# A change to a kernel

A Trainium2 kernel in raw Bass. Each change is traced through the code before it is run; then its result is given, and at the end why.

## The inputs

From the reference program:

~~~python
D_MODEL = 1024
BATCH = 1
SEQ = 512
DEPTH = 1
DEC_BATCH = 1
DEC_SEQ = 64
PAST_LEN = 512
CHUNK = 64
HEAD_DIM = 64
A_HEADS = 8
A_KV_HEADS = 2
A_GROUP = A_HEADS // A_KV_HEADS
WINDOW = 128
WIN_CHUNKS = WINDOW // CHUNK
B_HEADS = 4
D_FF = 2816
ROPE_THETA = 10000.0
RMS_EPS = 1e-6
Q_BLOCK = 128
A_Q_COLS = A_HEADS * HEAD_DIM
A_KV_COLS = A_KV_HEADS * HEAD_DIM
B_QK_COLS = 2 * B_HEADS * HEAD_DIM
B_V_COLS = B_HEADS * 2 * HEAD_DIM
IN_COLS = A_Q_COLS + 2 * A_KV_COLS + 2 * B_QK_COLS + B_V_COLS
MIX_WIDTH = A_Q_COLS + B_V_COLS
SCALE = HEAD_DIM ** -0.5
NEG = -1e30
kernel_name = "hybrid_swa_sink_diff_attn_macaron_step"
~~~

The reference program's inputs, by name, type and shape:

~~~text
x_prompt: float32 [1, 512, 1024]
x_sample: float32 [1, 64, 1024]
cache_a_k: float32 [1, 1, 128, 2, 64]
cache_a_v: float32 [1, 1, 128, 2, 64]
cache_b_k: float32 [1, 1, 512, 8, 64]
cache_b_v: float32 [1, 1, 512, 4, 128]
ffn1_norm: float32 [1, 1024]
ffn1_w_gate: float32 [1, 1024, 2816]
ffn1_w_up: float32 [1, 1024, 2816]
ffn1_w_down: float32 [1, 2816, 1024]
mix_norm: float32 [1, 1024]
w_in: float32 [1, 1024, 2304]
attn_sinks: float32 [1, 8]
lambda_q1: float32 [1, 64]
lambda_k1: float32 [1, 64]
lambda_q2: float32 [1, 64]
lambda_k2: float32 [1, 64]
subln_norm: float32 [1, 128]
w_out: float32 [1, 1024, 1024]
ffn2_norm: float32 [1, 1024]
ffn2_w_gate: float32 [1, 1024, 2816]
ffn2_w_up: float32 [1, 1024, 2816]
ffn2_w_down: float32 [1, 2816, 1024]
final_norm: float32 [1024]
~~~

## The kernel

This version passes the check below. Parts that the changes do not touch are left out, as marked.

~~~python
import concourse.bass as bass
import numpy as np
from concourse import mybir
from contextlib import ExitStack
FP32 = mybir.dt.float32
FP32R = mybir.dt.float32r
ALU = mybir.AluOpType
ACT = mybir.ActivationFunctionType
AX = mybir.AxisListType
P = 128
D_MODEL, D_FF = 1024, 2816
SEQ, DEC = 512, 64
TOK = SEQ + DEC
HALF = TOK // 2
HALF_TILES = -(-HALF // 128)
CHUNK, HEAD = 64, 64
PAST, A_PAST = 512, 128
# ... lines 18 to 21 left out
TAIL_FROM = 2 * PAIRED
TAIL = KF - TAIL_FROM
KH = KD // 2
PAIRS = 4
B_HEADS = 4
SEQ_TILES = SEQ // P
# ... lines 28 to 33 stand in the diff
RAW_WIDTH = 4608
PART = KH * P
PARTS = 7
H_TILES = PAIRED // 2 * PARTS // 2
X_AT = H_TILES - KD
EPS = 1e-6
NEG = -1e30
SCALE = HEAD ** -0.5
LAM_INIT = 0.2
BANK = 512
TILES = ["ka", "qa0", "qa1", "qa2", "qa3"] + [f"{n}b{h}" for h in range(B_HEADS) for n in "kq"]
# ... lines 45 to 66 left out
DOWN_SPLIT = 4
# ... lines 68 to 76 left out
    at = [0, 0, 0]
    run, landed = [None, 0, []], [0] * (RAW_SLOTS + BIG_SLOTS)
    def place(key, n_groups, n_units):
        kind = {"st": "big", "sd": "big", "dn": "dn"}.get(key[0], "small")
# ... lines 81 to 130 left out
B11, B21, B22, Q5, Q7, Q6, Q4 = 4, 5, 6, 0, 1, 2, 3
# ... lines 132 to 141 left out
    kind = key[0]
    if kind == "gu":
        return (SPLIT_LAST, SPLIT_Z, SPLIT_X)[(2 * key[2] + key[3]) % 3]
    if kind in ("oa", "ob") or kind == "qk" and key[1] >= FIRST_TILES:
# ... lines 146 to 148 left out
    kind = key[0]
    if kind == "gu":
        _, ffn, f, part = key
# ... lines 152 to 196 left out
        kind, t, _ = units[n]
# ... lines 198 to 209 left out
    for at, n in enumerate(scored):
        kind, head, i = units[n]
        parts = 2 if kind == "A" else 1
        for part in range(parts):
# ... lines 214 to 282 left out
    kind, _, i = UNITS[n]
    return kind[1:] == "s" or (kind == "A" and i == 1 and part == 1) or (kind == "B" and i == SEQ_TILES - 1)
def hybrid_step(nc, a, o):
    stack = ExitStack()
    with stack:
# ... lines 288 to 298 left out
        ident = sb("ident", [P, P])
        r_col = sb("r_col", [P, 2, 8])
# ... lines 301 to 320 left out
                    comb_flat[:, 4 * PART:4 * PART + (TAIL - DOWN_SPLIT) * P])
        with ExitStack() as att_mem:
            def am(name, shape, dt=FP32):
                return sb(name, shape, dt, att_mem)
            u_hi = am("u_hi", [P, KD, TOK], FP32R)
            u_lo = am("u_lo", [P, KD, TOK], FP32R)
# ... lines 327 to 333 stand in the diff
            q_a = am("q_a", [P, 2, SEQ])
            q_b = am("q_b", [P, 2, SEQ])
            probs_t = am("probs_t", [P, 2, BANK])
            o_b = am("o_b", [P, 2, TOK_TILES, P])
            neg_sink = am("neg_sink", [P, 20])
            sq_o = am("sq_o", [P, TOK_TILES, P])
# ... lines 340 to 346 stand in the diff
            st = am("st", [P, 2, 8, 4])
            ss_o = am("ss_o", [P, 7, 2, 8])
            inv_sum = am("inv_sum", [P, 2, TOK_TILES, 2])
            lam = am("lam", [P, 27])
            mix_lo = am("mix_lo", [P, KD, TOK], FP32R)
        turned, rope_x = ssq, sq
# ... lines 353 to 355 left out
        lvec = small[:, 21:21 + 4 * HEAD].rearrange("p (n d) -> p n d", n=4)
        acc = stack.enter_context(nc.psum_tensor("acc", [P, 8, BANK], FP32))
# ... lines 358 to 365 left out
        cache_in = sem("cache_in")
# ... lines 367 to 411 left out
        zeroed = sem("zeroed")
# ... lines 413 to 421 left out
        probs_t_ready = sem("probs_t_ready")
# ... lines 423 to 429 left out
        ob_turned = sem("ob_turned")
        mixhi_ready = sem("mixhi_ready")
        mix_ready = sem("mix_ready")
        kv_stored = sem("kv_stored")
        k_stored = [sem(f"k_stored{h}") for h in range(B_HEADS)]
# ... lines 435 to 444 left out
        T_BANK, O_BANK = 6, 7
        OUT_BANK = (2, 0, 4, 6, 0, 2, 4, 6)
        V_BANK = [2, 3, 0, 4, 5]
# ... lines 448 to 459 left out
        def width(p):
# ... lines 461 to 468 left out
        def raw_of(ffn, p):
            key, n = period_key(ffn, p), width(p)
# ... lines 471 to 473 left out
        def down_cols(t, d, part):
            first, last = ((0, DOWN_SPLIT), (DOWN_SPLIT, TAIL))[part]
            if d == KD - 2:
                return slots_of(t)[:, first:last, PART - P:PART]
            return t[:, first * P:last * P].rearrange("p (s n) -> p s n", n=P)
# ... lines 479 to 488 left out
        DOWN_BANK = (3, 7)
        def wait_up_free(engine, ffn, f):
            if f % 2:
                engine.wait_ge(h_ready, h_count(ffn, "B", f))
            else:
                engine.wait_ge(h_full, KF * ffn + f + 1)
        def part_cols(n):
            return slice(n * PART, (n + 1) * PART)
        def tile_bank(b):
            return T_BANK if b == 1 else 0
        def tile_users(b):
            name = TILES[b]
# ... lines 501 to 506 stand in the diff
        order_at = {n: i for i, n in enumerate(bank_order)}
        score_at = {n: i for i, n in enumerate(score_order)}
        probs_count = {n: i + 1 + sum(UNITS[x][0] == "A" for x in score_order[:i + 1]) for i, n in enumerate(score_order)}
        leaves = [ROUNDS[e[1]][0] for e in EVENTS if e[0] == "O" and leaves_after(*ROUNDS[e[1]])]
        pieces = [n for e, n in ((e[0], ROUNDS[e[1]][0] if e[0] == "O" else e[1]) for e in EVENTS
                                 if e[0] == "L" or e[0] == "O" and leaves_after(*ROUNDS[e[1]]))
                  if e == "L" or UNITS[n][0][0] == "A"]
        mix_count = {n: i + 1 for i, n in enumerate(pieces)}
        copy_count = {n: i + 1 for i, n in enumerate(n for n in leaves if UNITS[n][0][0] == "B")}
        def wait_outputs_left(pe, n):
            if UNITS[n][0][0] == "A":
# ... lines 518 to 533 left out
        def _(sp):
            def load_block(key, src, width):
                if ROOM[key]:
                    sp.wait_ge(split_ready, ROOM[key])
                sp.dma_start(raw[:, raw_at(key):raw_at(key) + width], src).then_inc(raw_in[LANDING[key][0]], 16)
# ... lines 539 to 549 left out
            def load_ffn(ffn):
# ... lines 551 to 558 left out
                for p in range(N_PERIODS):
# ... lines 560 to 563 left out
                    load_block(period_key(ffn, p), period_weights(ffn, p)[:, 0:3 * width(p)], 3 * width(p))
# ... lines 565 to 575 left out
            sp.dma_start(ident[:], a["ident"]).then_inc(ident_in, 16)
            load_ffn(0)
            def load_first(key):
                if key[0] == "v":
                    load_block(key, a["w_v"][key[1]], V_K * V_HALF)
# ... lines 581 to 585 left out
            sp.dma_start(trig[:], a["trig"]).then_inc(consts_in, 16)
            sp.dma_start(small[:], a["small"]).then_inc(consts_in, 16)
            for key in FIRST_BLOCKS[3:]:
                load_first(key)
            for b in range(len(TILES)):
                if b >= FIRST_TILES:
# ... lines 592 to 598 stand in the diff
                if b == 6:
                    sp.wait_ge(rope_done, 1)
                    sp.wait_ge(v_out, 2 * TOK_TILES)
# ... lines 602 to 612 stand in the diff
                    sp.dma_start(o["bk_p"][h], k_b[:, h % 2, :]).then_inc(k_stored[h], 16)
            for i in range(2 * KH):
                load_block((("oa", "ob")[i // KH], i % KH), a["w_out"][i], KD * P)
                if i == 2:
                    sp.wait_ge(rope_done, len(TILES))
                    h = B_HEADS - 1
# ... lines 619 to 621 left out
            for t in range(2):
                tok = slice(t * HALF, (t + 1) * HALF)
# ... lines 624 to 630 left out
            sp.wait_ge(kv_stored, KV_STORES)
            sp.wait_ge(bs_stored, 16)
            for h in range(B_HEADS):
                sp.wait_ge(k_stored[h], 16)
        @block.tensor
        def _(pe):
            def block_ready(key):
                pe.wait_ge(split_ready, GROUP[key] + 1)
            def feature_products(bank, base, k_in_block, hi, lo, k, first, last, token_halves=(0, 1)):
# ... lines 640 to 646 left out
            def token_sums(norm, bank):
                pe.wait_ge(ssq_added, KD * (norm + 1))
                for tt in range(TOK_TILES):
                    n_tok = P if tt < SEQ_TILES else DEC
# ... lines 651 to 696 left out
            def period_products(ffn, p):
                key = period_key(ffn, p)
                group, snaps = GROUP[key], 4 * (N_PERIODS * ffn + p)
                for n, (banks, c, slot) in enumerate(PRODUCTS):
# ... lines 701 to 704 left out
                    for k in range(k_tiles(p)):
                        if p == 0:
                            pe.wait_ge(c_ready, KH * ffn + k + 1)
                        elif key[0] == "sd" and key[3] == 0:
                            f = PAIRED * key[2] + 2 * k + 1
                            if f == KF - 1:
                                if n in (P1, P5):
                                    pe.wait_ge(h_ready, h_count(ffn, *(("E", f - 1) if n == P1 else ("A", f))))
                            elif n == P1:
                                pe.wait_ge(h_ready, max(h_count(ffn, "A", f), h_count(ffn, "B", f)))
# ... lines 715 to 735 left out
            def wait_down(ffn, d, k):
# ... lines 737 to 739 left out
                if d == KD - 2:
                    pe.wait_ge(h_ready, h_count(ffn, *(("A", KF - 5), ("A", KF - 5), ("A", KF - 3), ("A", KF - 3),
# ... lines 742 to 773 left out
            def final_sums(t):
# ... lines 775 to 778 left out
                for tt in range(HALF_TILES):
                    n_tok = min(P, HALF - tt * P)
# ... lines 781 to 797 left out
            def tile_step(b, k):
                if k == 0:
# ... lines 800 to 802 left out
                    elif b == 2:
                        pe.wait_ge(v_out, TOK_TILES + V_BANK.index(0) + 1)
# ... lines 805 to 821 left out
            for c in range(2):
                for kc in range(2):
                    key = ("v", 2 * c + kc)
                    block_ready(key)
                    for tt in range(TOK_TILES):
                        n_tok = P if tt < SEQ_TILES else DEC
                        if kc == 0:
                            if c == 1:
                                pe.wait_ge(v_out, tt + 1)
# ... lines 831 to 845 left out
            def scores(n):
# ... lines 847 to 851 left out
                if n == 0:
                    pe.wait_ge(v_out, 2 * TOK_TILES)
                if kind in ("As", "Bs"):
                    pe.wait_ge(cache_in, 64)
                if kind == "A":
                    for e in range(2):
                        rows = slice(HEAD * e, HEAD * e + HEAD)
                        for qi in range(2):
                            tile = 2 * i + qi
                            first = max(tile - 1, 0)
                            m = nc.tensor.matmul(
                                acc[:, bank + e, 256 * qi + (P if tile == 0 else 0):256 * (qi + 1)],
                                q_a[rows, t % 2, tile * P:(tile + 1) * P], k_a[rows, first * P:(tile + 1) * P],
                                start=True, stop=True)
                elif kind == "As":
                    m = nc.tensor.matmul(acc[:, bank, 0:A_PAST + DEC], q_diag[:, TILES.index(f"qa{t}") % 2, :],
                                         k_all_a[:], start=True, stop=True)
                elif kind == "B":
                    for e in range(2):
                        rows = slice(HEAD * e, HEAD * e + HEAD)
                        m = nc.tensor.matmul(acc[:, bank + e, 0:(i + 1) * P], q_b[rows, t % 2, i * P:(i + 1) * P],
                                             k_b[rows, t % 2, 0:(i + 1) * P], start=True, stop=True)
# ... lines 874 to 878 left out
            def transposes(r):
                n, part = ROUNDS[r]
                kind, t, i = UNITS[n]
                pe.wait_ge(probs_ready, probs_count[n] - (1 if kind == "A" and part == 0 else 0))
                if r == 0:
                    pe.wait_ge(x_out, 2)
                if r:
                    pe.wait_ge(probs_t_ready, r)
                pr = probs[:, score_at[n] % 2, :]
                if kind == "A":
                    for s in range(1 if i == 0 else 0, 4):
                        m = nc.tensor.transpose(acc[:, T_BANK, s * P:(s + 1) * P],
# ... lines 891 to 905 stand in the diff
                kind, t, i = UNITS[n]
                pe.wait_ge(probs_t_ready, r + 1)
                pt = probs_t[:, r % 2, :]
# ... lines 909 to 939 stand in the diff
                wait_scores_banks(pe, n)
                pe.wait_ge(ob_ready, h + 1)
# ... lines 942 to 949 stand in the diff
                if k % KH == 0:
                    if p or k:
                        pe.wait_ge(oa_added, 2 * p + k // KH)
                    else:
                        pe.wait_ge(x_out, len(TILES))
                if p == 0 and k < KH:
# ... lines 956 to 962 left out
            def ob_step(d, k):
                bank = OUT_BANK[d]
                if k == 0:
# ... lines 966 to 971 left out
                    elif d == 3:
                        pe.wait_ge(probs_t_ready, len(ROUNDS))
# ... lines 974 to 1009 left out
        def _(act):
            def hi_cols(cols, src, key, n_used):
# ... lines 1012 to 1014 left out
                nc.scalar.activation(cols, src, ACT.Copy).then_inc(hi_ready, 1)
            def hi_block(key):
                base, width = split_base(key), block_width(key)
# ... lines 1018 to 1022 left out
            def hi_loaded_sums(ffn, p):
# ... lines 1024 to 1026 left out
                nc.scalar.activation(parts_of(w_hi, P5, P7 - P5, p), loaded_of(ffn, p), ACT.Copy).then_inc(hi_ready, 1)
            def hi_sums(ffn, p):
                act.wait_ge(sum_ready, 2 * (N_PERIODS * ffn + p) + 2)
                act.wait_ge(block_used, former_used(ffn, p, P3))
                nc.scalar.activation(parts_of(w_hi, P6, P3 - P6, p), w_sum[:, :, 0:width(p)], ACT.Copy).then_inc(hi_ready, 1)
# ... lines 1032 to 1037 left out
            def hi_down(ffn, d, part):
                act.wait_ge(down_in, 32 * (2 * ffn + d - (KD - 2) + 1))
                act.wait_ge(block_used, UNIT[("st", ffn, KF - 1)] + ((DOWN_SPLIT, TAIL)[part] if d == KD - 2 else PARTS))
                nc.scalar.activation(down_cols(down_halves(d)[0], d, part), down_src(part), ACT.Copy).then_inc(hi_ready, 1)
# ... lines 1042 to 1045 left out
            def rms(norm, bank):
                act.wait_ge(sum_done, norm + 1)
                nc.scalar.activation(r_col[:, 0, 0:SEQ_TILES], acc[:, bank, 0:SEQ_TILES], ACT.Sqrt,
                                     scale=1.0 / D_MODEL, bias=eps[:, 0:1])
                nc.scalar.activation(r_col[0:DEC, 0, SEQ_TILES:TOK_TILES], acc[0:DEC, bank, SEQ_TILES:TOK_TILES],
                                     ACT.Sqrt, scale=1.0 / D_MODEL, bias=eps[0:DEC, 0:1]).then_inc(rms_done, 1)
            def row_of_roots(norm, bank):
                act.wait_ge(spread, norm + 1)
                nc.scalar.activation(rrow[:, :].rearrange("p (t n) -> p t n", t=2), acc[:, bank:bank + 2, 0:HALF],
                                     ACT.Copy).then_inc(r_ready, 1)
            def u_hi_part(norm, d):
                nc.scalar.activation((u_hi[:, d, :] if norm == 1 else h_hi[:, X_AT + d, :]), res[:, d, :], ACT.Copy,
                                     scale=gains[:, norm, d:d + 1]).then_inc(uhi_ready, 1)
# ... lines 1059 to 1073 left out
            def pair_hi_b(ffn_no, f):
# ... lines 1075 to 1080 left out
                nc.scalar.activation(pair_hi[:, at:at + 2, :], side[:, 6:8, :], ACT.Copy).then_inc(hhi_ready, 1)
            def pair_hi_a(ffn_no, f):
                act.wait_ge(q_ready, KF // 2 * ffn_no + f // 2 + 1)
                at, n = pair_slot(f, Q5), a_parts(f)
                nc.scalar.activation(pair_hi[:, at:at + n, :], side[:, 0:n, :], ACT.Copy).then_inc(hhi_ready, 1)
            def pair_hi_e(ffn_no, f):
                act.wait_ge(h_full, KF * ffn_no + f + 1)
                at = pair_slot(f, B11)
                nc.scalar.activation(pair_hi[:, at:at + 2, :], side[:, 4:6, :], ACT.Copy).then_inc(hhi_ready, 1)
            def comb_hi(ffn_no, j):
# ... lines 1091 to 1093 left out
                nc.scalar.activation(c_hi[:, j, 1:PARTS, :], b[:, 2:PARTS + 1, :], ACT.Copy).then_inc(chi_ready, 1)
            def plain_gate_up(ffn_no, f):
# ... lines 1096 to 1098 left out
                if f + 1 < PLAIN:
# ... lines 1100 to 1107 left out
                    if ffn_no and f == 0:
                        act.wait_ge(k_stored[B_HEADS - 1], 16)
# ... lines 1110 to 1123 left out
            def snap(to, ffn_no, p, n):
# ... lines 1125 to 1127 left out
                scale = (1.0 if key[0] == "st" else 0.5) * (-1.0 if n in (P5, P7) else 1.0)
                nc.scalar.activation(to, acc[:, PRODUCTS[n][0][side_of(p)], 0:HALF], ACT.Copy,
                                     scale=scale).then_inc(snapped, 1)
            def take_c21(ffn_no, p):
# ... lines 1132 to 1134 left out
                nc.scalar.activation(up[:, 0:HALF], acc[:, A_BANK[side_of(p)], 0:HALF], ACT.Copy,
                                     scale=-1.0).then_inc(c21_out, 1)
# ... lines 1137 to 1230 left out
            def next_square(ffn_no, i):
                norm = 2 * ffn_no + 1
                wait_finished(ffn_no, i)
                if i < 2:
                    act.wait_ge(h_ready, h_count(ffn_no, "A", KF - 1))
# ... lines 1236 to 1258 left out
            for c in range(2):
                for kc in range(2):
# ... lines 1261 to 1267 left out
                    if kc == 1:
                        for tt in range(TOK_TILES):
                            n_tok = P if tt < SEQ_TILES else DEC
                            if tt < TOK_TILES - 1:
                                act.wait_ge(v_done, (TOK_TILES - 1) * c + tt + 1)
                            else:
# ... lines 1274 to 1281 stand in the diff
                sl = score_at[n]
                par = sl % 2
                act.wait_ge(max_ready, sl + 1)
                if sl >= 2:
                    act.wait_ge(turned_done, last_round[score_order[sl - 2]] + 1)
                bank = pair(n)
                pr = probs[:, par, :]
                if kind == "A":
                    nc.scalar.activation(st[:, par, 3, :], st[:, par, 2, :], ACT.Exp)
                    for s in range(4):
                        m = nc.scalar.activation(pr[:, 256 * s:256 * (s + 1)],
                                                 acc[:, bank + s // 2, 256 * (s % 2):256 * (s % 2 + 1)], ACT.Exp,
                                                 scale=SCALE, bias=st[:, par, 1, s:s + 1],
                                                 accum_out=st[:, par, 4, s:s + 1])
                elif kind == "As":
                    nc.scalar.activation(st[:, par, 3, 0:1], st[:, par, 2, 0:1], ACT.Exp)
                    m = nc.scalar.activation(pr[:, 0:A_PAST + DEC], acc[:, bank, 0:A_PAST + DEC], ACT.Exp,
                                             scale=SCALE, bias=st[:, par, 1, 0:1], accum_out=st[:, par, 4, 0:1])
                elif kind == "B":
                    for e in range(2):
                        m = nc.scalar.activation(pr[:, BANK * e:BANK * e + (i + 1) * P], acc[:, bank + e, 0:(i + 1) * P],
                                                 ACT.Exp, scale=SCALE, bias=st[:, par, 1, e:e + 1],
                                                 accum_out=st[:, par, 4, e:e + 1])
                else:
                    m = nc.scalar.activation(pr[:, 0:TOK].rearrange("p (c n) -> p c n", c=2),
                                             acc[:, bank:bank + 2, 0:HALF], ACT.Exp,
                                             scale=SCALE, bias=st[:, par, 1, 0:1], accum_out=st[:, par, 4, 0:1])
                m.then_inc(exp_done, 1)
            def copy_turned(r):
                n, part = ROUNDS[r]
                kind, t, i = UNITS[n]
                act.wait_ge(turned_done, r + 1)
# ... lines 1314 to 1329 stand in the diff
                if not leaves_after(n, part):
                    return
                if kind[0] == "B":
                    act.wait_ge(o_done, r + 1)
                    if kind == "Bs":
                        if t >= 2:
                            act.wait_ge(ob_turned, t - 1)
                        nc.scalar.activation(o_b[0:DEC, t % 2, SEQ_TILES, :], acc[0:DEC, O_BANK, 0:P],
                                             ACT.Copy).then_inc(o_copied, 1)
                    else:
                        nc.scalar.activation(o_b[:, t % 2, 0:SEQ_TILES, :],
                                             acc[:, O_BANK, :].rearrange("p (t n) -> p t n", t=SEQ_TILES),
                                             ACT.Copy).then_inc(o_copied, 1)
# ... lines 1343 to 1345 left out
                    rows, tt = (slice(0, DEC), slice(SEQ_TILES, TOK_TILES)) if kind == "Bs" else \
                               (slice(0, P), slice(0, SEQ_TILES))
                    nc.scalar.activation(sq_o[rows, tt, :], o_b[rows, t % 2, tt, :],
                                         ACT.Square).then_inc(o_squared, 1)
            def root(n):
                h = UNITS[n][1]
                act.wait_ge(ss_ready, h + 1)
                nc.scalar.activation(ss_o[:, 3, h % 2, 0:TOK_TILES], ss_o[:, 0, h % 2, 0:TOK_TILES], ACT.Ln,
                                     scale=1.0 / P, bias=eps[:, 0:1]).then_inc(ss_log, 1)
                act.wait_ge(ss_log, h + 1)
                nc.scalar.activation(ss_o[:, 1, h % 2, 0:TOK_TILES], ss_o[:, 3, h % 2, 0:TOK_TILES], ACT.Exp,
                                     scale=-0.5).then_inc(ss_root, 1)
            def mix_hi_b(n):
                h = UNITS[n][1]
                act.wait_ge(ob_turned, h + 1)
# ... lines 1361 to 1363 left out
                nc.scalar.activation(mix_hi[:, PAIRS + h, SEQ:TOK], acc[:, bank + 1, 0:DEC], ACT.Copy,
                                     scale=lam[:, 6:7]).then_inc(mixhi_ready, 1)
# ... lines 1366 to 1378 left out
            act.wait_ge(kv_stored, KV_STORES)
# ... lines 1380 to 1384 left out
            for d in range(Y_GP):
                nc.scalar.activation((gate, up)[d][:], res[:, d, :], ACT.Copy,
                                     scale=gains[:, 3, d:d + 1]).then_inc(y_scaled, 1)
            for t in range(2):
# ... lines 1389 to 1395 left out
                nc.scalar.activation(r_col[:, 0, 0:full], acc[:, FINAL_BANK + t, 0:full], ACT.Sqrt,
                                     scale=1.0 / D_MODEL, bias=eps[:, 0:1])
                left = HALF - full * P
                nc.scalar.activation(r_col[0:left, 0, full:full + 1], acc[0:left, FINAL_BANK + t, full:full + 1],
                                     ACT.Sqrt, scale=1.0 / D_MODEL, bias=eps[0:left, 0:1]).then_inc(rms_done, 1)
                act.wait_ge(spread, 4 + 2 * t)
                nc.scalar.activation(rrow[:, tok], acc[:, COPY_BANK + t, 0:HALF], ACT.Copy).then_inc(final_r, 1)
        @block.vector
        def _(dve):
# ... lines 1405 to 1409 left out
            def lo_cols(cols, src, hi, group):
                dve.wait_ge(hi_ready, group + 1)
                return nc.vector.tensor_tensor(cols, src, hi.bitcast(FP32), ALU.subtract).then_inc(split_ready, 1)
            def lo_block(key):
                base, width = split_base(key), block_width(key)
# ... lines 1415 to 1425 left out
            def lo_a22(ffn, p):
                cols = slots_of(w_lo)[:, P4, 0:width(p)]
# ... lines 1428 to 1452 left out
            nc.vector.memset(r_col[:], 1.0).then_inc(set_up, 1)
# ... lines 1454 to 1481 left out
            def hidden(ffn_no, f):
# ... lines 1483 to 1486 left out
                to = up if f % 2 else h_even
                if f % 2 == 0 and f:
                    dve.wait_ge(h_ready, h_count(ffn_no, "A", f - 1))
                elif ffn_no and f == 0:
                    dve.wait_ge(h_ready, len(H_EVENTS))
                nc.vector.tensor_tensor(to, up, gate[:], ALU.mult).then_inc(h_full, 1)
# ... lines 1493 to 1501 left out
            def pair_lo_b(ffn_no, f):
                dve.wait_ge(hhi_ready, h_count(ffn_no, "B", f))
# ... lines 1504 to 1506 left out
            def pair_lo_a(ffn_no, f):
                dve.wait_ge(q_ready, KF // 2 * ffn_no + f // 2 + 1)
                dve.wait_ge(hhi_ready, h_count(ffn_no, "A", f))
# ... lines 1510 to 1541 left out
            def roots(norm):
                dve.wait_ge(rms_done, norm + 1)
                nc.vector.reciprocal(r_col[:, 1, 0:SEQ_TILES], r_col[:, 0, 0:SEQ_TILES]).then_inc(col_done, 1)
                nc.vector.reciprocal(r_col[0:DEC, 1, SEQ_TILES:TOK_TILES],
                                     r_col[0:DEC, 0, SEQ_TILES:TOK_TILES]).then_inc(col_done, 1)
                dve.wait_ge(ident_in, 16)
                dve.wait_ge(col_done, 2 * norm + 2)
                for tt in range(TOK_TILES):
                    n_tok = P if tt < SEQ_TILES else DEC
# ... lines 1551 to 1693 left out
            def down_out(ffn_no, d):
# ... lines 1695 to 1697 left out
                first, second = DOWN_BANK
# ... lines 1699 to 1736 left out
            for e in range(2):
                nc.vector.tensor_tensor_reduce(out=sq_o[:, e, 0:HEAD], in0=lvec[:, 2 * e, :],
                                               in1=lvec[:, 2 * e + 1, :], scale=1.0, scalar=0.0,
                                               op0=ALU.mult, op1=ALU.add,
                                               accum_out=lam[:, e:e + 1]).then_inc(lam_sums, 1)
            then(nc.vector.tensor_tensor(ident2[:], ident[:, 0:DEC], ident[:, DEC:2 * DEC], ALU.add))
            dve.wait_ge(lam_sums, 2)
# ... lines 1744 to 1749 stand in the diff
            then(nc.vector.tensor_tensor(lam[:, 4:5], lam[:, 3:4], lam[:, 2:3], ALU.subtract))
            then(nc.vector.tensor_scalar(lam[:, 4:5], lam[:, 4:5], -LAM_INIT, None, ALU.add))
            nc.vector.memset(lam[0:HEAD, 5:6], 1.0)
            nc.vector.tensor_copy(lam[HEAD:P, 5:6], lam[HEAD:P, 4:5])
            then(nc.vector.tensor_scalar(lam[:, 6:7], gsub, 1.0 - LAM_INIT, None, ALU.mult))
            nc.vector.tensor_copy(lam[:, 7:8], lam[:, 6:7]).then_inc(coef_ready, 1)
            lo_block(two_on(("v", 3)))
            def maxima(n):
# ... lines 1758 to 1763 left out
                if kind == "A":
# ... lines 1765 to 1772 left out
                    cols, at = slice(0, 4), 4 * t
                elif kind == "As":
                    then(nc.vector.reduce_max(s[:, 0, 0:1], acc[:, bank, 0:A_PAST + DEC], AX.X))
                    cols, at = slice(0, 1), 16 + t
                elif kind == "B":
# ... lines 1778 to 1781 left out
                if kind[0] == "A":
                    width = cols.stop
# ... lines 1784 to 1787 left out
                else:
                    cols = slice(0, 2 if kind == "B" else 1)
                    nc.vector.tensor_scalar(s[:, 1, cols], s[:, 0, cols], -SCALE, None, ALU.mult).then_inc(max_ready, 1)
            def normalise(n):
# ... lines 1792 to 1795 left out
                pr = probs[:, par, :]
                dve.wait_ge(exp_done, sl + 1)
                cols = slice(0, {"A": 4, "As": 1, "B": 2, "Bs": 1}[kind])
# ... lines 1799 to 1822 left out
            def outputs(r):
# ... lines 1824 to 1831 left out
                if kind[0] == "A":
                    to = slice(SEQ, TOK) if sample else slice(0, SEQ)
# ... lines 1834 to 1837 left out
            def head_squares(n):
# ... lines 1839 to 1843 left out
                nc.vector.tensor_tensor(ss_o[:, 0, t % 2, 0:TOK_TILES], ss_o[:, 6, t % 2, 0:TOK_TILES],
                                        ss_o[:, 5, t % 2, 0:TOK_TILES], ALU.mult).then_inc(ss_ready, 1)
            def head_norm(n):
                h = UNITS[n][1]
                head_squares(n)
                total, first, root, square, half = (ss_o[:, c, h % 2, 0:TOK_TILES] for c in range(5))
# ... lines 1850 to 1896 left out
            dve.wait_ge(kv_stored, KV_STORES)
# ... lines 1898 to 1918 left out
            def last_roots(t):
# ... lines 1920 to 1922 left out
                nc.vector.reciprocal(r_col[:, 1, 0:full], r_col[:, 0, 0:full]).then_inc(col_done, 1)
                nc.vector.reciprocal(r_col[0:left, 1, full:full + 1], r_col[0:left, 0, full:full + 1]).then_inc(col_done, 1)
                dve.wait_ge(col_done, 2 * (4 + t))
                for tt in range(HALF_TILES):
                    n_tok = min(P, HALF - tt * P)
# ... lines 1928 to 1949 left out
        def _(gp):
            steps = [0]
            def then(ins):
                steps[0] += 1
                ins.then_inc(gp_step, 1)
                gp.wait_ge(gp_step, steps[0])
            def rotated(dst):
                for part in range(8):
                    cols = slice(part * SEQ // 8, (part + 1) * SEQ // 8)
                    m = nc.gpsimd.tensor_tensor(dst[:, cols], rope_x[:, cols], turned[:, cols], ALU.add)
                return m
            def clear_sums(norm):
                nc.gpsimd.memset(ssq[:], 0.0).then_inc(ssq_zero, 1)
                gp.wait_ge(ssq_zero, norm)
            def sums(norm):
                gp.wait_ge(sum_done, SUMS_BEFORE[norm])
                if norm != 2:
                    gp.wait_ge(h_ready, h_count(norm // 2, "A", KF - 1))
                clear_sums(norm)
                for d in range(KD - 1 if norm == 3 else KD):
                    gp.wait_ge(sq_ready, KD * norm + d + 1)
                    gp.wait_ge(ssq_added, KD * norm + d)
                    square = h_even if norm != 2 and d % 2 else sq
                    nc.gpsimd.tensor_tensor(ssq[:], ssq[:], square, ALU.add).then_inc(ssq_added, 1)
            def add_weights(ffn):
                for p in range(N_PERIODS):
                    key = period_key(ffn, p)
                    slot, count = LANDING[key]
                    gp.wait_ge(parts_in[slot - RAW_SLOTS], count)
                    n = 2 * width(p)
                    nc.gpsimd.dma_start(loaded_sums[slot - RAW_SLOTS][:, 0:n], period_weights(ffn, p)[:, 0:n],
                                        accum_op=ALU.add).then_inc(raw_sum[slot - RAW_SLOTS], 16)
            add_weights(0)
            sums(1)
            gp.wait_ge(block_used, FFN1_UNITS)
            nc.gpsimd.memset(q_diag[:], 0.0).then_inc(zeroed, 1)
            gp.wait_ge(r_ready, 2)
            gp.wait_ge(consts_in, 32)
            for c in range(2):
                nc.gpsimd.tensor_tensor(trig[:, c, :], trig[:, c, :], rrow[:], ALU.mult).then_inc(trig_ready, 1)
            gp.wait_ge(trig_ready, 2)
            gp.wait_ge(zeroed, 1)
            for b, name in enumerate(TILES):
                gp.wait_ge(turn_done, b + 1)
                for part in range(6):
                    cols = slice(part * TOK // 6, (part + 1) * TOK // 6)
                    steps[0] += 1
                    nc.gpsimd.tensor_tensor(turned[:, cols], turned[:, cols], trig[:, 1, cols],
                                            ALU.mult).then_inc(gp_step, 1)
                gp.wait_ge(gp_step, steps[0])
                gp.wait_ge(x_out, b + 1)
                if name == "ka":
                    rotated(k_a)
                    m = nc.gpsimd.tensor_tensor(k_all_a[:, A_PAST:A_PAST + DEC], rope_x[:, SEQ:TOK],
                                                turned[:, SEQ:TOK], ALU.add)
                else:
# ... lines 2006 to 2008 left out
                    if former:
                        gp.wait_ge(scores_done, max(score_at[n] for n in former) + 1)
                    if name[0] == "k":
                        if int(name[2]) >= 2:
                            gp.wait_ge(k_stored[int(name[2]) - 2], 16)
# ... lines 2014 to 2016 left out
                    else:
# ... lines 2018 to 2021 left out
                        if before:
                            gp.wait_ge(scores_done, max(score_at[n] for n in before) + 1)
                        for e in range(2):
                            rows = slice(HEAD * e, HEAD * e + HEAD)
                            m = nc.gpsimd.tensor_tensor(q_diag[rows, b % 2, rows], rope_x[rows, SEQ:TOK],
# ... lines 2027 to 2030 left out
                gp.wait_ge(rope_done, b + 1)
# ... lines 2032 to 2034 left out
            gp.wait_ge(y_scaled, Y_GP)
            for part in range(2):
                gp.wait_ge(final_r, part + 1)
# ... lines 2038 to 2052 left out
def kernel(**inputs):
# ... lines 2054 to 2091 left out
    rows = np.concatenate([np.r_[t * HEAD:(t + 1) * HEAD, (t + PAIRS) * HEAD:(t + PAIRS + 1) * HEAD]
# ... lines 2093 to 2147 left out
~~~

## The check

Each version is built for the chip and then run in the instruction-level simulator with its race detector on. The run must end, and the outputs must be finite and agree with the reference within bounds. A version can fail by a data race, a semaphore race, a deadlock, NaN or inf, wrong values, a read of memory that it has not written, or a refusal by the build. The simulator fills memory that was never written with NaN and refuses most reads of bytes that still belong to an earlier tile. The race detector takes semaphore waits and drains, with what follows from them, as order. Queue order serves between TensorE's matmuls and transposes, except in the row-tile case below; on another engine it does not order a compute instruction's write after an earlier compute instruction's read, whatever the distance. It also counts as data races, when nothing orders them, two engines on one PSUM bank and 32-partition quadrant, reads included; two matmuls from different row tiles of one tiling mode into one bank and quadrant; and two Pool instructions in which different Q7 cores both read or both write the same 16 partitions, the cores being counted from each operand's start partition. A wait on an engine's compute instruction covers its earlier compute instructions. Most reads of SBUF or PSUM bytes last written under another tensor's name are refused, padding included.

## Change 1, to the kernel above

~~~diff
--- before.py
+++ after.py
@@ -28,6 +28,8 @@
 TOK_TILES = SEQ_TILES + 1
 V_COLS = 640
 V_HALF = V_COLS // 2
+V_B = 3 * HEAD
+V_WIDTH = V_B + B_HEADS * P
 V_K = KD // 2
 RAW_SLOTS, BIG_SLOTS = 3, 2
 RAW_SMALL, RAW_BIG = 1280, 1536
@@ -327,7 +329,7 @@
             mix_hi = am("mix_hi", [P, KD, TOK], FP32R)
             k_all_b = am("k_all_b", [P, B_HEADS, PAST + DEC])
             k_b = am("k_b", [P, 2, SEQ])
-            v_new = am("v_new", [P, TOK_TILES, V_COLS])
+            v_new = am("v_new", [P, TOK_TILES, V_WIDTH])
             v_past_b = am("v_past_b", [P, SEQ_TILES, BANK])
             probs = am("probs", [P, 2, 2 * BANK])
             trig = am("trig", [P, 2, TOK])
@@ -340,7 +342,7 @@
             k_a = am("k_a", [P, SEQ])
             q_diag = am("q_diag", [P, 2, P])
             k_all_a = am("k_all_a", [P, A_PAST + DEC])
-            v_past_a = am("v_past_a", [P, P])
+            v_past_a = am("v_past_a", [P, 4 * HEAD])
             small = am("small", [P, 16 + 4 + 1 + 4 * HEAD])
             ident2 = am("ident2", [P, DEC])
             diag = am("diag", [P, DEC])
@@ -501,6 +503,14 @@
             return [n for n, u in enumerate(UNITS) if u[0] != "L" and (
                 name == "ka" and u[0][0] == "A" or name == f"qa{u[1]}" and u[0][0] == "A"
                 or name[1] == "b" and int(name[2]) == u[1] and u[0][0] == "B")]
+        def two_heads(t):
+            return t.rearrange("p (e n) -> p e n", e=2)[:, :, 0:HEAD]
+        def by_head(t):
+            return t.rearrange("p (e n) -> p e n", e=2)
+        def one_head(e):
+            return slice(HEAD * e, HEAD * e + P)
+        def b_values(t):
+            return slice(V_B + P * t, V_B + P * (t + 1))
         score_order = [n for e, n, *_ in EVENTS if e == "S"]
         l_order = [n for e, n, *_ in EVENTS if e == "L"]
         bank_order = [n for e, n, *_ in EVENTS if e in "SL"]
@@ -592,7 +602,7 @@
                     load_first(("qk", b))
                 if b == 0:
                     sp.dma_start(k_all_a[:, 0:A_PAST], a["k_past_a"]).then_inc(cache_in, 16)
-                    sp.dma_start(v_past_a[:], a["v_past_a"]).then_inc(cache_in, 16)
+                    sp.dma_start(two_heads(v_past_a[:]), by_head(a["v_past_a"])).then_inc(cache_in, 16)
                 if b == 1:
                     sp.dma_start(k_all_b[:, :, 0:PAST], a["k_past_b"]).then_inc(cache_in, 16)
                     sp.dma_start(v_past_b[:], a["v_past_b"]).then_inc(cache_in, 16)
@@ -602,11 +612,11 @@
                     sp.dma_start(o["ak_p"], k_a[:, SEQ - A_PAST:SEQ]).then_inc(kv_stored, 16)
                     sp.wait_ge(cache_in, 64)
                     sp.dma_start(o["ak_s"], k_all_a[:, DEC:A_PAST + DEC]).then_inc(kv_stored, 16)
-                    sp.dma_start(o["av_p"], v_new[:, SEQ_TILES - 1, 0:P]).then_inc(kv_stored, 16)
-                    sp.dma_start(o["av_s"][0:DEC, :], v_past_a[DEC:A_PAST, :]).then_inc(kv_stored, 16)
-                    sp.dma_start(o["av_s"][DEC:A_PAST, :], v_new[0:DEC, SEQ_TILES, 0:P]).then_inc(kv_stored, 16)
-                    sp.dma_start(o["bv_p"], v_new[:, 0:SEQ_TILES, P:V_COLS]).then_inc(kv_stored, 16)
-                    sp.dma_start(o["bv_s"], v_new[0:DEC, SEQ_TILES, P:V_COLS]).then_inc(kv_stored, 16)
+                    sp.dma_start(by_head(o["av_p"]), two_heads(v_new[:, SEQ_TILES - 1, 0:4 * HEAD])).then_inc(kv_stored, 16)
+                    sp.dma_start(by_head(o["av_s"][0:DEC, :]), two_heads(v_past_a[DEC:A_PAST, :])).then_inc(kv_stored, 16)
+                    sp.dma_start(by_head(o["av_s"][DEC:A_PAST, :]), two_heads(v_new[0:DEC, SEQ_TILES, 0:4 * HEAD])).then_inc(kv_stored, 16)
+                    sp.dma_start(o["bv_p"], v_new[:, 0:SEQ_TILES, V_B:V_WIDTH]).then_inc(kv_stored, 16)
+                    sp.dma_start(o["bv_s"], v_new[0:DEC, SEQ_TILES, V_B:V_WIDTH]).then_inc(kv_stored, 16)
                 if b >= 8 and b % 2 == 0:
                     h = (b - 8) // 2
                     sp.wait_ge(rope_done, TILES.index(f"kb{h}") + 1)
@@ -891,15 +901,14 @@
                                                 pr[:, BANK * part + s * P:BANK * part + (s + 1) * P], ident[:])
                 elif kind == "As":
                     nc.tensor.transpose(acc[:, T_BANK, 0:P], pr[:, 0:P], ident[:])
-                    m = nc.tensor.transpose(acc[0:DEC, T_BANK, P:2 * P], pr[:, P:P + DEC], ident[:])
+                    m = nc.tensor.transpose(acc[:, T_BANK, P:2 * P], pr[:, P:2 * P], ident[:])
                 elif kind == "B":
                     for j in range(i + 1):
                         m = nc.tensor.transpose(acc[:, T_BANK, j * P:(j + 1) * P], pr[:, j * P:(j + 1) * P], ident[:])
                 else:
                     for j in range(TOK_TILES):
-                        rows = P if j < SEQ_TILES else DEC
-                        m = nc.tensor.matmul(acc[0:rows, T_BANK, j * DEC:(j + 1) * DEC],
-                                             pr[:, j * P:j * P + rows], diag[:], start=True, stop=True)
+                        m = nc.tensor.matmul(acc[:, T_BANK, j * DEC:(j + 1) * DEC],
+                                             pr[:, j * P:(j + 1) * P], diag[:], start=True, stop=True)
                 m.then_inc(turned_done, 1)
             def values(r):
                 n, part = ROUNDS[r]
@@ -909,31 +918,30 @@
                 if r and leaves_after(*ROUNDS[r - 1]):
                     wait_outputs_left(pe, ROUNDS[r - 1][0])
                 if kind == "A":
-                    rows = slice(HEAD * part, HEAD * part + HEAD)
                     for qi in range(2):
                         tile = 2 * i + qi
                         for s in range(1 if tile == 0 else 0, 2):
-                            m = nc.tensor.matmul(acc[rows, O_BANK, tile * P:(tile + 1) * P],
-                                                 v_new[:, tile - 1 + s, HEAD * part:HEAD * part + HEAD],
+                            m = nc.tensor.matmul(acc[:, O_BANK, tile * P:(tile + 1) * P],
+                                                 v_new[:, tile - 1 + s, one_head(part)],
                                                  pt[:, (2 * qi + s) * P:(2 * qi + s + 1) * P],
-                                                 start=s == (tile == 0), stop=s == 1)
+                                                 start=tile == 0 and part == 0, stop=s == 1 and part == 1,
+                                                 skip_group_check=True)
                 elif kind == "As":
                     for e in range(2):
-                        rows = slice(HEAD * e, HEAD * e + HEAD)
-                        nc.tensor.matmul(acc[rows, O_BANK, 0:DEC], v_past_a[:, rows], pt[:, e * DEC:(e + 1) * DEC],
-                                         start=True, stop=False)
-                        m = nc.tensor.matmul(acc[rows, O_BANK, 0:DEC], v_new[0:DEC, SEQ_TILES, rows],
-                                             pt[0:DEC, P + e * DEC:P + (e + 1) * DEC], start=False, stop=True)
+                        nc.tensor.matmul(acc[:, O_BANK, 0:DEC], v_past_a[:, one_head(e)], pt[:, e * DEC:(e + 1) * DEC],
+                                         start=e == 0, stop=False)
+                        m = nc.tensor.matmul(acc[:, O_BANK, 0:DEC], v_new[:, SEQ_TILES, one_head(e)],
+                                             pt[:, P + e * DEC:P + (e + 1) * DEC], start=False, stop=e == 1)
                 elif kind == "B":
                     for j in range(i + 1):
                         m = nc.tensor.matmul(acc[:, O_BANK, i * P:(i + 1) * P], pt[:, j * P:(j + 1) * P],
-                                             v_new[:, j, P * (t + 1):P * (t + 2)], start=j == 0, stop=j == i)
+                                             v_new[:, j, b_values(t)], start=j == 0, stop=j == i)
                 else:
                     for j in range(SEQ_TILES):
-                        nc.tensor.matmul(acc[0:DEC, O_BANK, 0:P], pt[:, j * DEC:(j + 1) * DEC],
+                        nc.tensor.matmul(acc[:, O_BANK, 0:P], pt[:, j * DEC:j * DEC + P],
                                          v_past_b[:, j, P * t:P * (t + 1)], start=j == 0, stop=False)
-                    m = nc.tensor.matmul(acc[0:DEC, O_BANK, 0:P], pt[0:DEC, SEQ_TILES * DEC:TOK_TILES * DEC],
-                                         v_new[0:DEC, SEQ_TILES, P * (t + 1):P * (t + 2)], start=False, stop=True)
+                    m = nc.tensor.matmul(acc[:, O_BANK, 0:P], pt[:, SEQ_TILES * DEC:SEQ_TILES * DEC + P],
+                                         v_new[:, SEQ_TILES, b_values(t)], start=False, stop=True)
                 m.then_inc(o_done, 1)
             def heads_back(n):
                 h = UNITS[n][1]
@@ -942,8 +950,7 @@
                 bank = pair(n)
                 for tt in range(SEQ_TILES):
                     nc.tensor.transpose(acc[:, bank, tt * P:(tt + 1) * P], o_b[:, h % 2, tt, :], ident[:])
-                nc.tensor.transpose(acc[:, bank + 1, 0:DEC], o_b[0:DEC, h % 2, SEQ_TILES, :],
-                                    ident[0:DEC, 0:DEC]).then_inc(ob_turned, 1)
+                nc.tensor.transpose(acc[:, bank + 1, 0:P], o_b[:, h % 2, SEQ_TILES, :], ident[:]).then_inc(ob_turned, 1)
             def oa_step(p, k):
                 if k == 0:
                     block_ready(("oa", p))
@@ -1274,8 +1281,12 @@
                                 hi_block(two_on(key))
                                 act.wait_ge(block_used, UNIT[key] + 1)
                             act.wait_ge(col_done, 4)
-                            nc.scalar.activation(v_new[0:n_tok, tt, c * V_HALF:(c + 1) * V_HALF],
-                                                 acc[0:n_tok, V_BANK[tt], 0:V_HALF], ACT.Copy,
+                            if c == 0:
+                                nc.scalar.activation(v_new[0:n_tok, tt, 0:HEAD], acc[0:n_tok, V_BANK[tt], 0:HEAD],
+                                                     ACT.Copy, scale=r_col[0:n_tok, 1, tt:tt + 1])
+                            first, to = (0, HEAD + V_HALF) if c else (HEAD, 2 * HEAD)
+                            nc.scalar.activation(v_new[0:n_tok, tt, to:to + V_HALF - first],
+                                                 acc[0:n_tok, V_BANK[tt], first:V_HALF], ACT.Copy,
                                                  scale=r_col[0:n_tok, 1, tt:tt + 1]).then_inc(v_out, 1)
             def exps(n):
                 kind, t, i = UNITS[n]
@@ -1314,16 +1325,9 @@
                 if r >= 2:
                     act.wait_ge(o_done, r - 1)
                 pt = probs_t[:, r % 2, :]
-                if kind == "As":
-                    nc.scalar.activation(pt[:, 0:P], acc[:, T_BANK, 0:P], ACT.Copy)
-                    m = nc.scalar.activation(pt[0:DEC, P:2 * P], acc[0:DEC, T_BANK, P:2 * P], ACT.Copy)
-                elif kind == "Bs":
-                    nc.scalar.activation(pt[:, 0:4 * DEC], acc[:, T_BANK, 0:4 * DEC], ACT.Copy)
-                    m = nc.scalar.activation(pt[0:DEC, 4 * DEC:5 * DEC], acc[0:DEC, T_BANK, 4 * DEC:5 * DEC], ACT.Copy)
-                else:
-                    cols = slice(P if kind == "A" and i == 0 else 0, BANK if kind == "A" else (i + 1) * P)
-                    m = nc.scalar.activation(pt[:, cols], acc[:, T_BANK, cols], ACT.Copy)
-                m.then_inc(probs_t_ready, 1)
+                width = {"A": BANK, "As": 2 * P, "B": (i + 1) * P, "Bs": TOK_TILES * DEC}[kind]
+                cols = slice(P if kind == "A" and i == 0 else 0, width)
+                nc.scalar.activation(pt[:, cols], acc[:, T_BANK, cols], ACT.Copy).then_inc(probs_t_ready, 1)
             def outputs(r):
                 n, part = ROUNDS[r]
                 kind, t, i = UNITS[n]
@@ -1744,6 +1748,10 @@
             nc.vector.tensor_scalar(neg_sink[:], small[:, 0:20], -1.0, None, ALU.mult)
             nc.vector.memset(sq_o[:], 1.0)
             nc.vector.memset(inv_sum[:], 1.0)
+            nc.vector.memset(v_new[:, :, HEAD:2 * HEAD], 0.0)
+            nc.vector.memset(v_new[DEC:P, SEQ_TILES, 0:HEAD], 0.0)
+            nc.vector.memset(v_new[DEC:P, SEQ_TILES, 2 * HEAD:V_WIDTH], 0.0)
+            nc.vector.memset(v_past_a[:, HEAD:2 * HEAD], 0.0)
             then(nc.vector.memset(o_b[:], 0.0))
             lo_block(two_on(("v", 2)))
             dve.wait_ge(lam_exp, 1)
~~~

### Trace

1. Hunks in order.
- Constants: `V_B` = 192, `V_WIDTH` = 192 + 512 = 704.
- `v_new` grows from [128,5,640] to [128,5,704]; `v_past_a` from [128,128] to [128,256].
- Helpers `two_heads`, `by_head`, `one_head`, `b_values`.
- SP load: `v_past_a` is loaded into columns 0:64 and 128:192, `cache_in` += 16 as before.
- SP stores `av_p`, `av_s`, `bv_p`, `bv_s` use the new columns; the number of `kv_stored` increments is unchanged.
- `transposes`: "As" reads `pr[:, P:2 * P]`; "Bs" reads `pr[:, j * P:(j + 1) * P]`; both write 128 partitions of bank 6.
- `values`: all outputs cover 128 partitions of bank 7; start flags change; operands widen.
- `heads_back`: full 128x128 transpose of `o_b[:, h % 2, SEQ_TILES, :]`.
- ACT value copy: split in two for `c == 0`; `v_out` on the second only.
- `copy_turned`: one copy over 128 partitions.
- DVE: four memsets on `v_new` and `v_past_a`.

2. Space. Growth is 5 x 64 x 4 = 1280 bytes plus 128 x 4 = 512 bytes per partition. The total cannot be formed, since allocations are left out.

3. Layout of `v_new`. For `c == 0`: acc 0:64 goes to columns 0:64; `first, to` = 64, 128, so acc 64:320 goes to 128:384. For `c == 1`: `to` = 384, acc 0:320 goes to 384:704. Head 1 sits at 128:192, B values at 192:704, matching `V_B`. `v_out` still counts 10, and a wait on the second copy covers the first.

4. DMA patterns. `two_heads` of 256 columns gives e-stride 128, width 64: columns 0:64 and 128:192. `by_head` of 128 columns gives [.,2,64]. Shapes agree. Columns 192:256 of `v_past_a` are never written; `one_head(1)` = 64:192 and `two_heads` both stop at 192, so nobody reads them.

5. Do the memsets overlap other writers? ACT writes rows 0:64 of tile 4 and never columns 64:128; the memsets take columns 64:128 of all tiles and rows 64:128 of tile 4. The cache DMA skips 64:128. All are disjoint. Readers on PE wait on `probs_t_ready`, which follows `turned_done`, `probs_ready`, `exp_done` and `max_ready`, a DVE increment issued after the memsets; a wait on an engine's compute instruction covers its earlier compute instructions. Whether `att_mem` bytes held earlier tensors is in lines left out; the neighbouring memsets of `sq_o`, `inv_sum`, `o_b` from the same stack bracket the new ones.

6. Accumulation for "A". `one_head(0)` = [head 0 | zeros], `one_head(1)` = [zeros | head 1], so part 0 fills rows 0:64 and part 1 rows 64:128, each adding zero elsewhere. Only tile 0, part 0 has `start`. The Trainium skill, PSUM — Partial Sum Buffer, states that the first flag clears the written-bits of the whole bank on the quadrants written, and that later matmuls overwrite where the bit is clear and add where it is set. Tile 0 (s = 1) clears bank 7; tile 1, s = 0 overwrites columns 128:256, s = 1 adds; tiles 2 and 3 likewise; part 1 adds. This holds if (i = 0, part 0) is first and no other group starts in bank 7 before `leaves_after` (i = 1, part 1). The order `ROUNDS` is left out. An interleaved output over the same columns would have overwritten bank 7 data before as well.

7. Accumulation for "As". e = 0 starts on columns 0:64, three further matmuls add. The second operand pair is `v_new[:, 4, one_head(e)]`, whose rows 64:128 are zero, against `pt[:, P + e * DEC:...]` rows 64:128, which are transposed stale `pr` columns 192:256. Zero times a finite value is zero, so the result depends on those columns having been written.

8. Were `pr` columns 192:256 written before an "As" transpose? `exps` for "As" writes `pr[:, 0:192]` only. Columns 192:256 of slot `score_at[n] % 2` come from an earlier unit of the same parity: an "A" unit writes 0:1024 (four pieces of 256), a "B" unit with i >= 1 writes 0:256. No memset of `probs` is added. With `TILES` starting "ka", "qa0", the first units belong to head group A0: two "A" units and one "As". If the order is A(0,0), A(0,1), As(0), slots 0 and 1 are filled fully before the third unit reuses slot 0. If "As" is scored first or second, its slot is fresh and the read meets unwritten bytes. The order `UNITS`/`EVENTS` is left out. The ordering of the stale read is sound: the earlier writer precedes this unit's `exp_done`, and the next writer waits `turned_done >= last_round[...] + 1`.

9. "Bs" transposes. j = 4 reads `pr[:, 512:640]`; `exps` writes 0:576. Columns 576:640 come from earlier "A" units (512:768) or "B" units (e = 1, 512:640 for any i). B units come after A heads in `TILES`, so both slots hold finite values by then. Output rows 64:128 of columns 256:320 meet the zeroed rows of `v_new[64:128, 4, 192:704]`.

10. "Bs" values. j = 0..3 read `pt[:, 64j:64j + 128]`, at most 192:320, inside the copied width 320. The last reads `pt[:, 256:384]`; columns 320:384 are stale from an earlier round in slot `r % 2`; an "A" round writes 128:512 or 0:512. They feed output partitions 64:128 only, and ACT copies `acc[0:DEC, O_BANK, 0:P]`. The next writer of the slot waits `o_done >= r - 1`, which covers this read. The earlier writer precedes `probs_t_ready >= r + 1`.

11. Wider PSUM writes. Bank 6 is rewritten after `probs_t_ready >= r`, and `copy_turned` reads after `turned_done >= r + 1`; every column it copies is now written on 128 partitions ("As" 0:256, "Bs" 0:320). Bank 7 is guarded by `wait_outputs_left`. All matmuls and transposes that the change touches now use 128 rows, so no row-tile pair arises among them.

12. `heads_back`. `o_b[64:128, ., 4, :]` was zeroed by `memset(o_b[:], 0.0)`; in-place normalising lines are left out, and `sq_o`, `inv_sum` were preset to 1.0, which points to finite rows. The output widens to columns 0:128 of `bank + 1`, under `wait_scores_banks`; ACT reads 0:64.

13. Build. `skip_group_check=True` lifts the group check on the "A" matmuls. Memsets start at partition 0 or 64. Operands are SBUF fp32 with PSUM outputs of at most 128 columns.

14. Weighing. No printed line gives a certain fault. Column maps, flags and semaphore counts agree. The riskiest new access is `pr[:, P:2 * P]` in the first "As" transpose, closed by the four-piece write `pr[:, 256 * s:256 * (s + 1)]` of an earlier "A" unit in that slot, provided the unseen order puts one first. The forecast is a pass.

Verdict before the run: it passes the check (chance of passing: 66 in 100).

### Result

The version passed the check. It also gave the right result on a Trainium2 chip.

## Why change 1 passed

A near version failed with a data race:

~~~text
RaceCondition: Serialization hazard (Pool instruction with Q7 core 4 writing SBUF partitions 64-79 then Pool instruction with Q7 core 0 writing SBUF partitions 64-79): the earlier instruction is Pool instruction #46 and engine Pool is only synchronized with Pool instructions through #42 when the current instruction issues; two Q7 cores both reading, or both writing, the same 16 SBUF partitions at the same time can corrupt data and hang the Pool engine (seen on trn2 hardware). Make the Pool engine wait for the earlier instruction's completion before it issues the current one.
Earlier instruction:
[cut]
~~~

From that version to this one:

~~~diff
--- before.py
+++ after.py
@@ -1749,4 +1749,8 @@
             nc.vector.memset(sq_o[:], 1.0)
             nc.vector.memset(inv_sum[:], 1.0)
+            nc.vector.memset(v_new[:, :, HEAD:2 * HEAD], 0.0)
+            nc.vector.memset(v_new[DEC:P, SEQ_TILES, 0:HEAD], 0.0)
+            nc.vector.memset(v_new[DEC:P, SEQ_TILES, 2 * HEAD:V_WIDTH], 0.0)
+            nc.vector.memset(v_past_a[:, HEAD:2 * HEAD], 0.0)
             then(nc.vector.memset(o_b[:], 0.0))
             lo_block(two_on(("v", 2)))
@@ -1992,10 +1996,6 @@
             for c in range(2):
                 nc.gpsimd.tensor_tensor(trig[:, c, :], trig[:, c, :], rrow[:], ALU.mult).then_inc(trig_ready, 1)
-            nc.gpsimd.memset(v_new[:, :, HEAD:2 * HEAD], 0.0).then_inc(zeroed, 1)
-            nc.gpsimd.memset(v_new[DEC:P, SEQ_TILES, 0:HEAD], 0.0).then_inc(zeroed, 1)
-            nc.gpsimd.memset(v_new[DEC:P, SEQ_TILES, 2 * HEAD:V_WIDTH], 0.0).then_inc(zeroed, 1)
-            nc.gpsimd.memset(v_past_a[:, HEAD:2 * HEAD], 0.0).then_inc(zeroed, 1)
             gp.wait_ge(trig_ready, 2)
-            gp.wait_ge(zeroed, 5)
+            gp.wait_ge(zeroed, 1)
             for b, name in enumerate(TILES):
                 gp.wait_ge(turn_done, b + 1)
~~~

The widened matmuls multiply padding: `one_head` spans columns 64:128, and `v_new[:, SEQ_TILES, ...]` now includes rows 64:128. Four memsets must zero that padding without racing each other. Here they stand on the Vector queue, on disjoint bytes. A chain whose waits are printed, though some of its increments are in left-out lines, orders them before TensorE's reads: `then(nc.vector.memset(o_b[:], 0.0))`, `max_ready`, `exp_done`, `probs_ready`, `turned_done`, `probs_t_ready`; the check counts a wait on an engine's compute instruction as covering its earlier compute instructions.

The near version issued the same memsets on Pool, each with `.then_inc(zeroed, 1)` and no wait between them before `gp.wait_ge(zeroed, 5)`. The deciding rule comes from the check and the message: cores are counted from each operand's start partition, and two different Q7 cores must not both write the same 16 partitions unsynchronized. An operand from partition 0 gives 64-79 to core 4; `v_new[DEC:P, ...]` starts at 64 and gives them to core 0. The likely pair is `memset(v_new[:, :, HEAD:2 * HEAD], 0.0)` (#46, the message's earlier instruction) and `memset(v_new[DEC:P, SEQ_TILES, 0:HEAD], 0.0)`. Disjoint columns do not help.

The Trainium skill, GPSIMD Engine Reference, states that consecutive Pool instructions do not order the cores. The Pool version on a chip: not run. On VectorE the Q7 rule does not apply.

The trace in hindsight. The forecast was right. Step 5 decided it, with disjoint memsets and the wait chain from `max_ready`; steps 3 and 6 closed the column map (0:64, 128:384, 384:704) and the start flags. Step 5 did not remark that the engine choice matters: on Pool the memsets starting at partition 64 race. Steps 2, 5 (earlier owners of `att_mem` bytes), 6 (`ROUNDS`), 8 and 9 (unit order) and 12 (normalising lines) rested on left-out lines; step 13 assumed what `skip_group_check=True` does. The pass settles that space suffices, and the chip run confirms the bank 7 accumulation.

To carry over. When padding memsets are added with operands starting at different partitions (0 and 64), check the engine: on Pool, two instructions whose different Q7 cores write the same 16 partitions need a wait or an explicit drain between them, even on disjoint columns.
